# A change to a kernel

A Trainium2 kernel in raw Bass. Each change is traced through the code before it is run; then its result is given, and at the end why.

## The inputs

From the reference program:

~~~python
D_MODEL = 1024
BATCH = 1
SEQ = 512
DEPTH = 1
DEC_BATCH = 8
DEC_SEQ = 4
PAST_LEN = 4096
PAGE_SIZE = 128
D_CONV = D_MODEL // 2
D_ATTN = D_MODEL - D_CONV
HEAD_DIM = 64
N_HEADS = D_ATTN // HEAD_DIM
N_KV = 2
GQA_R = N_HEADS // N_KV
N_BR = 3
CONV_W = 3
BLK = 64
N_SEL = 16
WINDOW = 512
WIN_QB = 128
NW = WINDOW // WIN_QB
SEL_QC = 32
CMP_HID = HEAD_DIM
D_FF = ((8 * D_MODEL // 3) + 127) // 128 * 128
KV_W = 2 * N_KV * HEAD_DIM
D_IN = 3 * D_CONV + D_ATTN + 3 * KV_W + N_BR * N_HEADS
ALPHA = (2.0 * DEPTH) ** 0.25
BETA = (8.0 * DEPTH) ** -0.25
SCALE = HEAD_DIM ** -0.5
LN_EPS = 1e-5
NEG = -1e30
FORCE = 1e4
kernel_name = 'hybrid_shortconv_nsa_macaron_deepnorm_step'
_drawn_inputs = setup_inputs
def setup_inputs(seed: int = 0) -> dict:
    key = jax.random.key(seed)
    ks = iter(jax.random.split(key, 40))
    def nrm(shape, scale):
        return jax.random.normal(next(ks), shape, jnp.float32) * scale
    n_pages = PAST_LEN // PAGE_SIZE
    n_phys = (5 * DEC_BATCH * n_pages + 3) // 4
    win_rows = min(WINDOW, PAST_LEN)
    d = D_MODEL
    inp = {}
    inp['x_prompt'] = nrm((BATCH, SEQ, d), 1.0)
    inp['x_sample'] = nrm((DEC_BATCH, DEC_SEQ, d), 1.0)
    inp['cache_cmp_kv'] = nrm((DEPTH, n_phys, PAGE_SIZE, 2, N_KV, HEAD_DIM), 1.0)
    inp['cache_sel_kv'] = nrm((DEPTH, n_phys, PAGE_SIZE, 2, N_KV, HEAD_DIM), 1.0)
    inp['state_win_kv'] = nrm((DEPTH, DEC_BATCH, win_rows, 2, N_KV, HEAD_DIM), 1.0)
    inp['state_conv'] = nrm((DEPTH, DEC_BATCH, CONV_W - 1, D_CONV), 1.0)
    perm = jax.random.permutation(next(ks), n_phys)
    inp['page_table'] = perm[:DEC_BATCH * n_pages].reshape(DEC_BATCH, n_pages).astype(jnp.int32)
    inp['ffa_gate'] = nrm((DEPTH, d, D_FF), d ** -0.5)
    inp['ffa_up'] = nrm((DEPTH, d, D_FF), d ** -0.5)
    inp['ffa_down'] = nrm((DEPTH, D_FF, d), BETA * D_FF ** -0.5)
    inp['ln1_g'] = 1.0 + nrm((DEPTH, d), 0.02)
    inp['ln1_b'] = nrm((DEPTH, d), 0.02)
    inp['w_in'] = nrm((DEPTH, d, D_IN), d ** -0.5)
    inp['b_in'] = nrm((DEPTH, D_IN), 0.02)
    inp['w_conv'] = nrm((DEPTH, CONV_W, D_CONV), CONV_W ** -0.5)
    inp['cmp_w1'] = nrm((DEPTH, 2, BLK, HEAD_DIM, CMP_HID), (BLK * HEAD_DIM) ** -0.5)
    inp['cmp_w2'] = nrm((DEPTH, 2, CMP_HID, HEAD_DIM), CMP_HID ** -0.5)
    inp['cmp_pe'] = nrm((DEPTH, BLK, 2, HEAD_DIM), 0.1)
    inp['w_out'] = nrm((DEPTH, d, d), BETA * d ** -0.5)
    inp['ln2_g'] = 1.0 + nrm((DEPTH, d), 0.02)
    inp['ln2_b'] = nrm((DEPTH, d), 0.02)
    inp['ffb_gate'] = nrm((DEPTH, d, D_FF), d ** -0.5)
    inp['ffb_up'] = nrm((DEPTH, d, D_FF), d ** -0.5)
    inp['ffb_down'] = nrm((DEPTH, D_FF, d), BETA * D_FF ** -0.5)
    inp['ln3_g'] = 1.0 + nrm((DEPTH, d), 0.02)
    inp['ln3_b'] = nrm((DEPTH, d), 0.02)
    return inp
def setup_inputs(seed=0):
    import zlib
    import numpy as np
    out = dict(_drawn_inputs(seed))
    spreads = {}
    factors = {'cache_cmp_kv': 3.346,
     'cache_sel_kv': 5.694,
     'cmp_pe': 6.684,
     'ln2_g': 2.789,
     'ln2_b': 2.91,
     'ln3_g': 2.86,
     'ln3_b': 2.806}
    for name, (base, spread) in spreads.items():
        noise = np.random.default_rng([zlib.crc32(name.encode()), seed]).standard_normal(out[name].shape)
        drawn = base * np.exp(spread * noise) if base else spread * noise
        out[name] = __import__('jax').numpy.asarray(drawn.astype(out[name].dtype))
    for name, factor in factors.items():
        out[name] = (out[name] * factor).astype(out[name].dtype)
    return out
~~~

## The kernel

This version passes the check below. Parts that the changes do not touch are left out, as marked.

~~~python
from contextlib import ExitStack
import concourse.bass as bass
from concourse import mybir
F32 = mybir.dt.float32
F32R = mybir.dt.float32r
BF16 = mybir.dt.bfloat16
I32 = mybir.dt.int32
ALU = mybir.AluOpType
ACT = mybir.ActivationFunctionType
AX = mybir.AxisListType.X
DS = bass.ds
D = 1024
SEQ = 512
NB = 8
NQ = 4
NS = NB * NQ
T = SEQ + NS
HALF = T // 2
# ... lines 19 to 21 left out
FH = FT // 2
DC = 512
HD = 64
G = 2
R = 4
NH = G * R
BR = 3
BLK = 64
PAGE = 128
NPG = 32
NPHYS = 320
NBLK = NPG * 2
KVW = 256
# ... lines 35 to 48 left out
OFF_G = OFF_KV + 3 * KVW
# ... lines 50 to 53 left out
USES = {"ffa": (0, 0), "proj": (FT, FT), "out": (FT + 12, FT + 11), "ffb": (FT + 16, FT + 15)}
FILLS = {"ffa": (0, 0), "proj": (FT, FT), "out": (FT + 24, FT + 22), "ffb": (FT + 36, FT + 34)}
# ... lines 56 to 68 stand in the diff
C_REC = C_M1
C_F = 120
class Steps:
    def __init__(self, eng, sem):
        self.eng, self.sem, self.n, self.i = eng, sem, 0, None
# ... lines 74 to 77 left out
    def settle(self):
        if self.i is None:
            self.eng.wait_ge(self.sem, self.n)
        else:
            i, first, per, start = self.i
            self.eng.wait_ge(self.sem, (i - first) * per + self.n)
# ... lines 84 to 90 left out
def trunk(nc, x_prompt, x_sample, cache_cmp, cache_sel, state_win, state_conv, page_table,
# ... lines 92 to 95 left out
    with ctx:
        def sb(name, shape, dt=F32, stack=ctx):
            return stack.enter_context(nc.sbuf_tensor(name, shape, dt))
# ... lines 99 to 103 left out
        mean_w = sb("mean_w", [128, 128])
        eps = sb("eps", [128, 1])
        par = sb("par", [128, 96])
        x = sb("x", [128, KC, T])
        pages_sb = sb("pages_sb", [1, NB * NPG], I32)
# ... lines 109 to 115 stand in the diff
        new_mask = sb("new_mask", [128, 2, NS], BF16)
        qbd = sb("qbd", [128, NB, NS])
        qn = [sb(f"qn{n}", [128, NS]) for n in range(2)]
# ... lines 119 to 123 left out
        selneg = sb("selneg", [128, 2, NBLK], BF16)
# ... lines 125 to 131 left out
        w1p = sb("w1p", [128, 2, HD, HD], F32, up)
        up.close()
# ... lines 134 to 151 stand in the diff
        hl = sb("hl", [128, FH, T], F32R, ffn)
        draw = [sb(f"draw{n}", [128, FH, 128], F32, ffn) for n in range(2)]
# ... lines 154 to 207 left out
        ring = ExitStack()
        ghi = [sb(f"ghi{n}", [128, KC, 128], F32R, ring) for n in range(2)]
# ... lines 210 to 216 stand in the diff
        cb = sb("cb", [128, NB, 2, OB], F32, mid)
        pcs = sb("pcs", [128, 2, NBLK], F32, mid)
        pct = sb("pct", [64, 2, 128], F32, mid)
        imp = sb("imp", [128, 2, NBLK], F32, mid)
        rest = sb("rest", [128, 2, NBLK], F32, mid)
        gt = sb("gt", [128, 2, NBLK], F32, mid)
        eq = sb("eq", [128, 2, NBLK], F32, mid)
        pre = sb("pre", [128, 2, NBLK], F32, mid)
# ... lines 225 to 236 left out
        ps = ctx.enter_context(nc.psum_tensor("ps", [128, 8, 512], F32))
# ... lines 238 to 240 left out
        small_in_psum, par_ready = sem("small_in_psum"), sem("par_ready")
# ... lines 242 to 250 left out
        sq_ready, var_ready, std_ready = sem("sq_ready"), sem("var_ready"), sem("std_ready")
        scaled, normed, norm_hi, norm_lo = sem("scaled"), sem("normed"), sem("norm_hi"), sem("norm_lo")
# ... lines 253 to 261 stand in the diff
                 "dma_page1_pool", "hidx_in_psum", "pads_ready", "hid_operand_ready", "hidp_in_psum", "hidp_ready",
                 "kcp_in_psum", "kcp_ready", "rep_in_psum", "vbd_ready", "spt_in_psum", "spt_by_act", "spt_by_dve",
# ... lines 264 to 272 left out
        def count_from_one(eng, sems):
            for s in sems:
                eng.sem_inc(s, ONE)
        def page_loads(eng, dst, at, first, pool, landed):
            for j in range(0, UP, 8):
                _, numbers = nc.values_load_multi_w_load_instructions(
                    pages_sb[0:1, DS(first + j, 8)], engines=[eng.engine], min_val=0, max_val=NPHYS - 1,
                    skip_runtime_bounds_check_because="the DMA itself checks its bounds")
                for k, page in enumerate(numbers):
                    eng.dma_start(dst[:, DS(at + (j + k), 1), :], pool[0, DS(page, 1)].rearrange("o p c g d -> p o (c g d)")
# ... lines 283 to 293 stand in the diff
            rows.append((R_BC, b_in[0, 0:OFF_Q].rearrange("(a b) -> a b", b=128)))
            rows.append((R_BKV, b_in[0, OFF_KV:OFF_G].rearrange("(a b) -> a b", b=128)))
            rows.append((R_WC, w_conv[0].rearrange("i (a b) -> (i a) b", b=128)))
            for row, src in rows:
                sp.dma_start(prow[row:row + src.shape[0], :], src).then_inc(dma_par, 16)
            for g in range(G):
                sp.dma_start(prow[R_BQ:R_BQ + R, g * HD:g * HD + HD],
                             b_in[0, OFF_Q + g * R * HD:OFF_Q + (g + 1) * R * HD].rearrange("(r d) -> r d", d=HD)
# ... lines 302 to 325 stand in the diff
                    with sp.Fori(0, FH) as i:
                        for s, w in enumerate((gate, up)):
                            col = sp.snap((i + half * FH) * 128)
                            free = sp.snap(i + (USES[phase][s] + half * FH + ONE))
                            sp.wait_ge(w_lo[s], free)
                            sp.dma_start(graw[s][:], w[0].rearrange("(k p) f -> p k f", p=128)[:, :, DS(col, 128)]
                                         ).then_inc(dma_w[s], 16)
                    if n == 0 and half == 0:
                        sp.wait_ge(q["kc_in_psum"], GROUPS)
                    with sp.Fori(0, KC // 2) as i:
                        for s in range(2):
                            col = sp.snap((2 * i + s) * 128)
                            free = sp.snap(i + ((2 * n + half) * (KC // 2) + ONE))
                            sp.wait_ge(d_lo[s], free)
                            sp.dma_start(draw[s][:], down_w[0, half * FH * 128:(half + 1) * FH * 128, :].rearrange(
                                "(k p) f -> p k f", p=128)[:, :, DS(col, 128)]).then_inc(dma_d[s], 16)
            ffn_loads(0, ffa_gate, ffa_up, ffa_down)
            w_in_k = w_in[0].rearrange("(k p) f -> p k f", p=128)
            for t in range(NT):
                s = t % 2
                sp.wait_ge(w_lo[s], USES["proj"][s] + t // 2 + ONE)
                for part in range(2):
# ... lines 348 to 350 left out
                    else:
                        wide = BR * NH if t == NT - 1 else 128
# ... lines 353 to 357 left out
            for c in range(2):
                for h in range(2):
                    sp.dma_start(w1p[h * BLK:(h + 1) * BLK, c, :, :], cmp_w1[0, c]).then_inc(q["dma_cmp_w"], 16)
# ... lines 361 to 366 left out
            sp.dma_start(p_conv[0, 0], ctok[NS - 2:NS, 0, :]).then_inc(q["state_stored"], 16)
# ... lines 368 to 370 left out
            for j, (prompt, sample) in enumerate(((p_cmp, s_cmp), (p_sel, s_sel), (p_win, s_win))):
# ... lines 372 to 375 left out
                if j < 2:
                    sp.dma_start(sample[0].rearrange("n q c g d -> (n q) (c g d)"),
                                 kvtok[0:NS, QT, 2 * j:2 * j + 2, :]).then_inc(stored, 16)
# ... lines 379 to 384 left out
            def sample_loads(b, i):
                sp.dma_start(win[b][:], state_win[0, DS(i * 2 + b, 1)].rearrange("o (c p) k g d -> p (o c) (k g d)", p=128)
                             ).then_inc(q[f"dma_win{b}"], 16)
                with sp.Fori(0, 2 - b) as k:
                    page_loads(sp, pages[b], k * UP, k * UP + (i * 2 + b) * NPG, cache_sel, q[f"dma_page{b}"])
# ... lines 390 to 392 left out
            sample_loads(1, 0)
            sp.wait_ge(stored, 16 * n_stored)
# ... lines 395 to 401 stand in the diff
            for t in range(KC):
                s = t % 2
# ... lines 404 to 406 left out
                cols = slice(t * 128, (t + 1) * 128)
# ... lines 408 to 414 left out
            for t in range(QT + 1):
# ... lines 416 to 419 left out
                else:
                    sp.dma_start(y_sample.rearrange("n q d -> (n q) d"), yout[0:NS, t, :]).then_inc(stored, 16)
# ... lines 422 to 425 left out
        def _(pool):
            steps = Steps(pool, pool_step)
            pool.memset(prow, 0.0).then_inc(prow_clear, 1)
            steps(pool.memset(ident[:], 0.0))
# ... lines 430 to 438 stand in the diff
            steps(pool.memset(blk_neg[:], 0.0))
            steps(pool.memset(blk_ok[:], 1.0))
# ... lines 441 to 456 left out
            def residual(n):
                for k in range(KC):
                    pool.wait_ge(norm_lo, n * KC + k + 1)
                    pool.tensor_scalar(x[:, k, :], x[:, k, :], ALPHA, None, ALU.mult).then_inc(q["residual"], 1)
# ... lines 461 to 470 left out
            def taps(cols, source):
                for tap in (2, 1, 0):
                    for t in range(4):
# ... lines 474 to 479 left out
                        if tap < 2 and t % 2:
                            steps.settle()
                            for k in range(2):
                                z = zc[:, 8 + t - 1 + k, cols][:, first:]
                                steps(pool.tensor_tensor(z, z, tap_u[k][:, cols][:, first:], ALU.add))
                            steps.settle()
                    steps.settle()
            taps(slice(0, SEQ), lambda t, tap: (zc[:, 4 + t, 0:SEQ - (2 - tap)], 2 - tap))
            pool.wait_ge(q["gates_ready"], 1)
            taps(slice(SEQ, T), lambda t, tap: (sext[:, t, :, tap:tap + NQ], 0))
# ... lines 490 to 501 stand in the diff
        @block.tensor
        def _(pe):
            count_from_one(pe, (*d_used, q["s_pv0"], q["s_pv1"], q["pv"], q["s_scores"], q["s_probs_t"]))
            def product(out, hi, lo, xhi, xlo, chunks, parts=None, last_h=None):
                last = None
                for k in range(chunks):
                    if parts is not None:
                        pe.wait_ge(norm_lo, parts + k + 1)
# ... lines 510 to 520 left out
            nc.tensor.transpose(ps[:, 7, 0:128], prow, ident[:]).then_inc(small_in_psum, 1)
            pe.wait_ge(dma_x, 32)
            for k in range(KC):
                if k == 3:
                    pe.wait_ge(par_ready, 1)
                if k >= 4:
                    pe.wait_ge((q["x_by_act"], q["x_by_dve"])[k % 2], (k - 4) // 2 + 1)
                b = 2 * (k % 4)
                for t in range(QT):
                    nc.tensor.transpose(ps[:, b, t * 128:(t + 1) * 128], xin[:, t, k * 128:(k + 1) * 128], ident[:])
                nc.tensor.transpose(ps[:, b + 1, 0:NS], xin_s[:, k * 128:(k + 1) * 128],
                                    ident[0:NS, 0:NS]).then_inc(xt_in_psum, 1)
# ... lines 533 to 558 stand in the diff
                for half in range(2):
                    before = n * FT + half * FH
                    def tile(i, parts=None):
                        for s, (done, bank) in enumerate(((sg_ready, 0), (ht_ready, 2))):
                            pe.wait_ge(w_lo[s], i + (uses[s] + half * FH + 1) + ONE)
                            if parts is None:
                                pe.wait_ge(done, i + before + ONE)
                            product(ps[:, bank:bank + 2, :], ghi[s], glo[s], xh, xl, KC, parts if s == 0 else None
# ... lines 567 to 581 left out
            def norm_products(n):
                pe.wait_ge(csum_step, (KC + 1) * (n + 1))
                for h in range(2):
                    nc.tensor.matmul(ps[:, h, 0:HALF], mean_w[:], csum[:, h * HALF:(h + 1) * HALF],
                                     start=True, stop=True).then_inc(mean_ready, 1)
                for h in range(2):
                    for k in range(KC):
                        if k % 4 == 0:
                            pe.wait_ge(sq_ready, 4 * n + 2 * h + k // 4 + 1)
# ... lines 591 to 610 stand in the diff
            compressed(GROUPS - 1)
            pe.wait_ge(q["x_lo"], KC // 2)
            pe.wait_ge(q["kc_ready"], GROUPS)
# ... lines 614 to 644 left out
            pe.wait_ge(q["qbd_ready"], 1)
# ... lines 646 to 669 left out
            pe.wait_ge(q["pcs_ready"], 1)
# ... lines 671 to 674 left out
            last.then_inc(q["imp_in_psum"], 1)
            pe.wait_ge(q["dma_cmp_w"], 16 * 8)
            pe.wait_ge(q["hid_operand_ready"], 1)
            for d in range(0, HD, 4):
                for c in range(2):
                    for h in range(2):
                        part = slice(c * 64 + h * 32, c * 64 + h * 32 + 32)
# ... lines 682 to 685 left out
            pe.wait_ge(q["pct_ready"], 1)
# ... lines 687 to 699 left out
            pe.wait_ge(q["hidp_ready"], 1)
# ... lines 701 to 708 left out
            pe.wait_ge(q["pct_ready"], 1)
# ... lines 710 to 793 left out
            def keys_t(b, i, n):
                pe.wait_ge(q[f"dma_page{b}"], (i + 1) * ((2 - b) * UP * 16))
                if b == 1:
                    pe.wait_ge(q["dma_page1_pool"], (i + 1) * (UP * 16))
# ... lines 798 to 894 left out
        def _(act):
            count_from_one(act, (sg_ready, hh_ready, q["kt_by_act"], q["s_probs"], q["s_pt_act"]))
            def split_w(s, use, fills):
                act.wait_ge(dma_w[s], fills)
                act.wait_ge(w_used[s], use)
                act.activation(ghi[s][:], graw[s][:], ACT.Copy).then_inc(w_hi[s], 1)
            def split_d(s, use):
# ... lines 902 to 915 stand in the diff
                for half in range(2):
                    before = n * FT + half * FH
                    def copy_h(j):
                        act.wait_ge(ht_ready, j + (before + 1) + ONE)
                        act.activation(hh[:, DS(j, 1), :], ht[:], ACT.Copy).then_inc(hh_ready, 1)
# ... lines 921 to 940 left out
            def norm_scale(n):
# ... lines 942 to 949 left out
                for h in range(2):
                    hs = slice(h * HALF, (h + 1) * HALF)
                    act.wait_ge(var_ready, 2 * n + h + 1)
                    act.activation(rstd[:, hs], ps[:, 2 + h, 0:HALF], ACT.Sqrt, bias=eps[:]).then_inc(std_ready, 1)
                g, b = R_LN + 16 * n, R_LN + 16 * n + 8
                affine = lambda out, part, k: act.activation(out, part, ACT.Identity, scale=par[:, g + k:g + k + 1],
                                                             bias=par[:, b + k:b + k + 1])
# ... lines 957 to 961 left out
                else:
                    for h in range(2):
                        for k in range(KC):
                            if k % 4 == 0:
# ... lines 966 to 993 stand in the diff
                        act.activation(xh[:, k:k + 2, :], x[:, k:k + 2, :], ACT.Copy).then_inc(q["x_hi"], 1)
            act.wait_ge(q["kc_in_psum"], GROUPS)
# ... lines 996 to 999 left out
            def z_result(dst, col, s, i, func=ACT.Identity):
                act.wait_ge(w_used[s], i + (USES["proj"][s] + 1))
                act.activation(dst.rearrange("p o (h t) -> p (o h) t", h=2), ps[:, 2 * s:2 * s + 2, 0:HALF], func,
                               bias=par[:, DS(col, 1)]).then_inc(z_out[s], 1)
# ... lines 1004 to 1015 left out
            for nh in range(2):
                last = act.activation(pcs[:, nh, :], ps[:, 0, nh * NBLK:(nh + 1) * NBLK], ACT.Exp,
                                      bias=small[:, C_NCM + nh:C_NCM + nh + 1],
                                      accum_out=small[:, C_CSUM + nh:C_CSUM + nh + 1])
            last.then_inc(q["ecmp_ready"], 1)
            act.wait_ge(q["maxima_ready"], 2)
            for k in range(4):
                last = act.activation(pnew[:, k, :], ps[:, 1, k * NS:(k + 1) * NS], ACT.Exp,
                                      bias=small[:, C_NNM + k:C_NNM + k + 1],
                                      accum_out=small[:, C_NSUM + k:C_NSUM + k + 1])
# ... lines 1026 to 1032 stand in the diff
            act.activation(w_cmp, w_cmp, ACT.Exp).then_inc(q["ep_ready"], 1)
            act.wait_ge(q["op_in_psum"], 1)
            act.activation(po[:], ps[:, 4:8, :], ACT.Copy).then_inc(q["op_ready"], 1)
            units = [(t, br) for t in range(QT) for br in range(2)]
            U = len(units)
            def prompt_head(r):
                act.wait_ge(q["s_pv0"], r + ONE)
                act.wait_ge(q["s_pv1"], r + ONE)
                for j in range(U + 2):
# ... lines 1042 to 1048 left out
                    if j < U:
                        t, br = units[j]
                        act.wait_ge(q["negmax"], r * U + (j + 1))
                        for g in range(G):
                            col = 2 * j + g
# ... lines 1054 to 1071 left out
            def probs_t_s(b, i, n):
                act.wait_ge(q["s_probs_t"], n + 1 + ONE)
                act.activation(pwt[:, 4:8, :].rearrange("p k t -> p (k t)"), ps[:, 6, :], ACT.Copy)
                act.activation(pwt[:, 8, :], ps[:, 7, 256:384], ACT.Copy).then_inc(q["s_pt_act"], 1)
# ... lines 1076 to 1087 left out
            act.activation(xh[:, R:KC, :], yconv[:], ACT.Copy).then_inc(q["at_hi"], 1)
            act.wait_ge(q["o_added"], R)
            act.activation(xh[:, 0:R, 0:SEQ], po[:], ACT.Copy).then_inc(q["at_hi"], 1)
# ... lines 1091 to 1105 left out
            for t in range(QT + 1):
                w = 128 if t < QT else NS
                act.wait_ge(q["y_in_psum"], t + 1)
                act.activation(yout[0:w, t, 0:512], ps[0:w, 4 + 2 * (t % 2), :], ACT.Copy).then_inc(q["y_by_act"], 1)
        @block.vector
        def _(dve):
# ... lines 1112 to 1114 left out
                dve.wait_ge(w_hi[s], use + 1)
                dve.tensor_tensor(glo[s][:], graw[s][:], ghi[s][:].bitcast(F32), ALU.subtract).then_inc(w_lo[s], 1)
# ... lines 1117 to 1123 stand in the diff
            steps(dve.tensor_reduce(small[:, F:F + 32].rearrange("p (x q) -> p x q", q=NQ), by_head, AX, ALU.add))
            dve.tensor_reduce(fold[:], ident[:].rearrange("p (c r) -> p r c", c=CH), AX, ALU.add)
            steps.settle()
            dve.tensor_copy(same[:].rearrange("p (x r q) -> p x r q", r=R, q=NQ),
                            small[:, F:F + 32].rearrange("p (x o q) -> p x o q", o=1, q=NQ).broadcast_to([128, 8, R, NQ]))
            steps(dve.tensor_reduce(small[:, 0:NQ], ident[:, 0:NS].rearrange("p (x q) -> p q x", q=NQ), AX, ALU.add))
            steps(dve.tensor_reduce(small[:, 16:32].rearrange("p (n q) -> p n q", q=NQ),
                                    ident[:].rearrange("p (n x q) -> p n q x", n=4, q=NQ), AX, ALU.add))
# ... lines 1132 to 1138 left out
            for nh in range(2):
                last = dve.tensor_scalar(new_mask[:, nh, 16 * nh:16 * nh + 16], small[:, 32:48], -1.0, -NEG,
                                         ALU.add, ALU.mult)
            last.then_inc(q["masks_ready"], 1)
            dve.wait_ge(small_in_psum, 1)
            dve.tensor_copy(par[:], ps[:, 7, 0:96]).then_inc(par_ready, 1)
            for k in range(1, KC, 2):
                dve.wait_ge(xt_in_psum, k + 1)
# ... lines 1147 to 1176 stand in the diff
                    for j in range(KC // 2):
                        part = slice(2 * j, 2 * j + 2)
                        dve.wait_ge(q["x_hi"], j + 1)
                        dve.tensor_tensor(xl[:, part, :], x[:, part, :], xh[:, part, :].bitcast(F32), ALU.subtract
                                          ).then_inc(q["x_lo"], 1)
                        dve.wait_ge(q["x_lo"], j + 1)
                        steps(dve.tensor_scalar(x[:, part, :], x[:, part, :], ALPHA, None, ALU.mult))
                    steps.settle()
            def ffn_values(n):
                uses = USES[("ffa", "ffb")[n]]
                for half in range(2):
                    before = n * FT + half * FH
                    def gated(j):
# ... lines 1190 to 1193 left out
                        dve.tensor_tensor(ht[:].rearrange("p (h t) -> p h t", h=2), ps[:, 2:4, 0:HALF],
                                          sg[:].rearrange("p (h t) -> p h t", h=2), ALU.mult).then_inc(ht_ready, 1)
# ... lines 1196 to 1235 left out
            def norm_values(n):
# ... lines 1237 to 1246 left out
                for h in range(2):
# ... lines 1248 to 1250 left out
                    if n == 2:
                        steps.settle()
                        wide = rstd[:, hs].rearrange("p (o t) -> p o t", o=1).broadcast_to([128, 4, HALF])
                        for k in range(0, KC, 4):
                            dve.tensor_tensor(x[:, k:k + 4, hs], x[:, k:k + 4, hs], wide, ALU.mult).then_inc(scaled, 1)
                if n < 2:
# ... lines 1257 to 1262 left out
                    for k in range(KC):
                        dve.tensor_tensor(x[:, k, :], x[:, k, :], rstd[:], ALU.mult).then_inc(scaled, 1)
# ... lines 1265 to 1282 left out
            for h in range(2):
                rows = slice(h * BLK, (h + 1) * BLK)
# ... lines 1285 to 1299 left out
            last.then_inc(q["qbd_ready"], 1)
            dve.wait_ge(q["ctok_in_psum"], 1)
            dve.tensor_copy(ctok[:, 0, :], ps[0:NS, 2, :])
            dve.tensor_copy(ctok[:, 1, :], ps[0:NS, 3, :]).then_inc(q["ctok_ready"], 1)
# ... lines 1304 to 1310 left out
            dve.wait_ge(q["ecmp_ready"], 1)
            steps(dve.reciprocal(small[:, C_CSUM:C_CSUM + 2], small[:, C_CSUM:C_CSUM + 2]))
            steps.settle()
            for nh in range(2):
                last = dve.tensor_scalar(pcs[:, nh, :], pcs[:, nh, :], small[:, C_CSUM + nh:C_CSUM + nh + 1], None,
                                         ALU.mult)
            last.then_inc(q["pcs_ready"], 1)
            dve.wait_ge(q["gates_in_psum"], 1)
            dve.tensor_copy(gate_s[:].rearrange("p k n -> p (k n)"), ps[:, 2, 0:BR * R * NS])
            dve.tensor_copy(sext[:, :, :, 0:2], ps[:, 3, 128:192].rearrange("p (t n i) -> p t n i", t=4, i=2))
            steps(dve.tensor_copy(gate_p[:], ps[:, 3, 0:128].rearrange("p (t k) -> p t k", t=QT)[:, :, 0:BR * NH]))
            steps.settle()
            dve.engine_nop().then_inc(q["gates_ready"], 1)
# ... lines 1324 to 1331 stand in the diff
            both = range(2)
            cand = [imp[:, nh, mid_blocks] for nh in both]
# ... lines 1334 to 1378 left out
            dve.tensor_copy(pnt[:].rearrange("p k r -> p (k r)"), ps[0:NS, 1, :]).then_inc(q["pnewt_ready"], 1)
# ... lines 1380 to 1395 left out
            wide = mx.rearrange("p (x o) -> p x o", o=1).broadcast_to([128, 32, 8])
            steps(dve.tensor_reduce(mx, by_row, AX, ALU.max)); steps.settle()
            dve.tensor_tensor(by_row, by_row, wide, ALU.subtract).then_inc(q["sp_shifted"], 1)
# ... lines 1399 to 1408 left out
            dve.tensor_tensor(by_row, by_row, wide, ALU.mult).then_inc(q["pp_ready"], 1)
# ... lines 1410 to 1421 left out
            def prompt_head(r):
# ... lines 1423 to 1445 left out
                dve.tensor_tensor(po[:, DS(r, 1), :], ps[:, 6:7, :], po[:, DS(r, 1), :], ALU.add).then_inc(q["o_added"], 1)
# ... lines 1447 to 1501 left out
            dve.tensor_scalar(cbf[:, :, OB - 1], neg_all[:], 1.0 / CH, None, ALU.mult).then_inc(q["cb_scaled"], 1)
# ... lines 1503 to 1548 left out
            dve.tensor_tensor(out_o, out_o, sum_o[:, 2], ALU.add).then_inc(q["os_ready"], 1)
# ... lines 1550 to 1552 left out
            def add_out(t):
# ... lines 1554 to 1556 left out
                dve.tensor_tensor(xt, ps[:, 2 * s:2 * s + 2, 0:HALF], xt, ALU.add).then_inc(q["out_added"], 1)
                dve.wait_ge(q["out_added"], t + 1)
                dve.wait_ge(csum_step, KC + 1 + t + 1)
                dve.tensor_tensor(csum[:], x[:, t, :], csum[:], ALU.add).then_inc(csum_step, 1)
# ... lines 1561 to 1596 left out
~~~

## The check

Each version is built for the chip and then run in the instruction-level simulator with its race detector on. The run must end, and the outputs must be finite and agree with the reference within bounds. A version can fail by a data race, a semaphore race, a deadlock, NaN or inf, wrong values, a read of memory that it has not written, or a refusal by the build. The simulator fills memory that was never written with NaN and refuses most reads of bytes that still belong to an earlier tile.

## Change 1, to the kernel above

~~~diff
--- before.py
+++ after.py
@@ -56,13 +56,16 @@
 PER_FILL = {"ffa": 1, "proj": 2, "out": 3, "ffb": 1}
 NT = ZC + ZR
 UP = NPG // 2
-PARTS = ((0, 1, 2), (3, 4, 5), (6, 7, 8), (9, 10, 11), (15, 12, 13, 14))
-FIRST = (3, 0, 3, 0, 2)
-GROUPS = len(PARTS)
+BATCHES = ((0, 1), (2, 3), (4, 5), (6,), (7,))
+FIRST = (0, 4, 0, 4, 6)
+LANDED = ("dma_cpage0", "dma_cpage1", "dma_cpage0", "dma_cpage1", "dma_cpage2")
+GROUPS = len(BATCHES)
 PLACE = UP * KVW
 PLACES0 = 2 * KC * T - 2 * PLACE
-GW = 4 * 2 * UP
-SPAN = PLACES0 + 6 * PLACE + 2 * HD * 128 + 2 * 2 * G * GW
+W1_AT = PLACES0 + 8 * PLACE
+HID_AT = W1_AT + 2 * HD * HD
+HIDW = G * 2 * NBLK
+SPAN = HID_AT + 2 * HIDW
 ONE = 1
 C_NCM, C_CSUM, C_M1, C_M2, C_CNT, C_NNM, C_NSUM, C_PNM, C_PSUM = 0, 2, 4, 20, 36, 38, 42, 46, 62
 C_MX = 82
@@ -109,7 +112,7 @@
         kc_all = sb("kc_all", [128, NB, NBLK])
         vc_all = sb("vc_all", [64, NB, 128])
         w2 = sb("w2", [128, 2, HD])
-        hid_bias = sb("hid_bias", [128, 3])
+        hid_bias = sb("hid_bias", [128, 1])
         same = sb("same", [128, 128])
         fold = sb("fold", [128, NS])
         win_mask = sb("win_mask", [128, 128], BF16)
@@ -134,18 +137,15 @@
         first = ExitStack()
         span = sb("span", [128, SPAN], F32, first)
         first.close()
-        place = [span[:, PLACES0 + k * PLACE:PLACES0 + (k + 1) * PLACE] for k in range(6)]
-        cpages = [span[:, PLACES0 + at * PLACE:PLACES0 + (at + len(parts)) * PLACE].rearrange("p (a c) -> p a c", c=KVW)
-                  for at, parts in zip(FIRST, PARTS)]
-        xin = place[0].rearrange("p (t d) -> p t d", d=D)
-        w1 = span[:, PLACES0 + PLACE:PLACES0 + 3 * PLACE].rearrange("p (c d h) -> p c d h", c=2, d=HD)
-        prow = place[5][:, 0:128]
-        xin_s = place[5][0:NS, 128:128 + D]
-        at = PLACES0 + 6 * PLACE
-        wbd = span[:, at:at + 2 * HD * 2 * HD].rearrange("p (c d a h) -> p c d a h", c=2, d=HD, a=2)
-        at += 2 * HD * 2 * HD
-        hid = [span[:, at + k * 2 * G * GW:at + (k + 1) * 2 * G * GW].rearrange(
-            "p (c g u b) -> p c g u b", c=2, g=G, u=4) for k in range(2)]
+        place = [span[:, PLACES0 + k * PLACE:PLACES0 + (k + 1) * PLACE] for k in range(8)]
+        cpages = [span[:, PLACES0 + at * PLACE:PLACES0 + (at + 2 * len(batches)) * PLACE].rearrange(
+            "p (a c) -> p a c", c=KVW) for at, batches in zip(FIRST, BATCHES)]
+        xin = place[7].rearrange("p (t d) -> p t d", d=D)
+        prow = place[6][:, 0:128]
+        xin_s = place[6][0:NS, 128:128 + D]
+        w1 = span[:, W1_AT:HID_AT].rearrange("p (c d h) -> p c d h", c=2, d=HD)
+        hid = [span[:, HID_AT + k * HIDW:HID_AT + (k + 1) * HIDW].rearrange("p (g n b) -> p g n b", g=G, b=NBLK)
+               for k in range(2)]
         page0 = sb("page0", [128, 2 * KC * T])
         ffn = ExitStack()
         hh = sb("hh", [128, FH, T], F32R, ffn)
@@ -210,7 +210,6 @@
         glo = [sb(f"glo{n}", [128, KC, 128], F32R, ring) for n in range(2)]
         graw = [sb(f"graw{n}", [128, KC, 128], F32, ring) for n in range(2)]
         pe_sb = sb("pe_sb", [128, 2, HD], F32, ring)
-        pe_sum = sb("pe_sum", [128, 2, HD], F32, ring)
         ring.close()
         mid = ExitStack()
         po = sb("po", [128, R, SEQ], F32, mid)
@@ -253,9 +252,9 @@
         z_out = [sem("z_out0"), sem("z_out1")]
         tok_in_psum, tok_out = sem("tok_in_psum"), sem("tok_out")
         stored = sem("stored")
-        names = ("dma_first", "dma_cmp_w", "dma_cpage0", "dma_cpage1", "hid_in_psum", "hid_ready", "kc_in_psum",
-                 "kc_ready", "wbd_by_act", "wbd_by_dve", "zeros_ready", "x_by_act", "x_by_dve", "x_hi", "x_lo",
-                 "pe_summed", "bias_ready", "qbd_ready", "ecmp_ready", "pcs_ready", "imp_in_psum", "pct_ready",
+        names = ("dma_first", "dma_cmp_w", "dma_cpage0", "dma_cpage1", "dma_cpage2", "hid_in_psum", "hid_ready", "kc_in_psum",
+                 "kc_ready", "x_by_act", "x_by_dve", "x_hi", "x_lo",
+                 "pe_in_psum", "bias_ready", "qbd_ready", "ecmp_ready", "pcs_ready", "imp_in_psum", "pct_ready",
                  "ocs_in_psum", "ocs_ready", "sel_ready", "selt_in_psum", "selt_ready", "s_small_in_psum",
                  "maxima_ready", "pnew_ready", "pnewt_in_psum", "pnewt_ready", "onew_in_psum", "onew_ready",
                  "gates_in_psum", "gates_ready", "dma_conv", "u_ready", "conv_ready", "ctok_in_psum", "ctok_ready",
@@ -283,11 +282,18 @@
                                   ).then_inc(landed, 16)
         def group_loads(eng, g, k0, k1):
             with eng.Fori(k0, k1) as k:
-                page_loads(eng, cpages[g], k * UP, (k + (PARTS[g][k0] - k0)) * UP, cache_cmp, q[f"dma_cpage{g % 2}"])
+                page_loads(eng, cpages[g], k * UP, (k + 2 * BATCHES[g][0]) * UP, cache_cmp, q[LANDED[g]])
         @block.sync
         def _(sp):
+            sp.dma_start(pages_sb[:], page_table.rearrange("(a n) g -> a (n g)", a=1)).then_inc(q["dma_first"], 16)
             sp.dma_start(xin, x_prompt[0].rearrange("(t p) d -> p t d", p=128)).then_inc(dma_x, 16)
             sp.dma_start(xin_s, x_sample.rearrange("n q d -> (n q) d")).then_inc(dma_x, 16)
+            for h in range(2):
+                rows = slice(h * BLK, (h + 1) * BLK)
+                for c in range(2):
+                    sp.dma_start(w1[rows, c, :, :], cmp_w1[0, c]).then_inc(q["dma_cmp_w"], 16)
+                sp.dma_start(w2[rows, :, :], cmp_w2[0].rearrange("c h d -> h c d")).then_inc(q["dma_first"], 16)
+            sp.dma_start(pe_sb[0:BLK, :, :], cmp_pe[0]).then_inc(q["dma_first"], 16)
             sp.wait_ge(prow_clear, 1)
             rows = [(R_LN + 8 * n, a[0].rearrange("(a b) -> a b", b=128))
                     for n, a in enumerate((ln1_g, ln1_b, ln2_g, ln2_b, ln3_g, ln3_b))]
@@ -302,24 +308,15 @@
                              ).then_inc(dma_par, 16)
             sp.dma_start(prow[R_BG:R_BG + 1, 0:BR * NH],
                          b_in[0, OFF_G:OFF_G + BR * NH].rearrange("(a b) -> a b", a=1)).then_inc(dma_par, 16)
-            sp.dma_start(pages_sb[:], page_table.rearrange("(a n) g -> a (n g)", a=1)).then_inc(q["dma_first"], 16)
-            for h in range(2):
-                rows = slice(h * BLK, (h + 1) * BLK)
-                for c in range(2):
-                    sp.dma_start(w1[rows, c, :, :], cmp_w1[0, c]).then_inc(q["dma_cmp_w"], 16)
-                sp.dma_start(w2[rows, :, :], cmp_w2[0].rearrange("c h d -> h c d")).then_inc(q["dma_first"], 16)
-                sp.dma_start(pe_sb[rows, :, :], cmp_pe[0]).then_inc(q["dma_first"], 16)
-            sp.wait_ge(q["dma_first"], 16 * 5)
-            group_loads(sp, 0, 0, 2)
-            sp.wait_ge(q["pe_summed"], 1)
+            sp.wait_ge(q["dma_first"], 16 * 4)
+            group_loads(sp, 0, 2, 4)
+            sp.wait_ge(par_ready, 1)
             sp.wait_ge(q["x_by_act"], KC // 2)
             sp.wait_ge(q["x_by_dve"], KC // 2)
             group_loads(sp, 1, 0, 2)
             for g in range(2, GROUPS):
-                sp.wait_ge(q["hid_in_psum"], g - 1)
-                group_loads(sp, g, len(PARTS[g]) - 3, len(PARTS[g]) - 1)
-            sp.wait_ge(q["hid_in_psum"], GROUPS - 1)
-            group_loads(sp, GROUPS - 1, 0, 1)
+                sp.wait_ge(q["hid_in_psum"], min(g - 1, 2))
+                group_loads(sp, g, 0, len(BATCHES[g]))
             def ffn_loads(n, gate, up, down_w):
                 phase = ("ffa", "ffb")[n]
                 for half in range(2):
@@ -395,7 +392,7 @@
             with sp.Fori(1, NB // 2) as i:
                 for b in range(2):
                     free = sp.snap(i + ONE)
-                    sp.wait_ge(q["dma_first"], 16 * 5)
+                    sp.wait_ge(q["dma_first"], 16 * 4)
                     sp.wait_ge(q[f"s_pv{b}"], free)
                     sample_loads(b, i)
             w_o = w_out[0]
@@ -430,9 +427,6 @@
             steps(pool.memset(causal[:], 0.0))
             pool.memset(mean_w[:], 1.0 / D).then_inc(const_ready, 1)
             pool.memset(eps[:], EPS).then_inc(const_ready, 1)
-            pool.memset(wbd[:, 1], 0.0).then_inc(q["zeros_ready"], 1)
-            for tile in hid:
-                pool.memset(tile, 0.0).then_inc(q["zeros_ready"], 1)
             for tile in (qbd, win_mask):
                 pool.memset(tile[:], 0.0)
             pool.memset(new_mask[:], NEG)
@@ -490,12 +484,12 @@
             pool.tensor_tensor(yconv[:], zc[:, 0:4, :], zc[:, 8:12, :], ALU.mult).then_inc(q["conv_ready"], 1)
             pool.wait_ge(q["hidp_in_psum"], 1)
             pool.memset(qs[:], 0.0).then_inc(q["pads_ready"], 1)
-            pool.wait_ge(q["dma_first"], 16 * 5)
+            pool.wait_ge(q["dma_first"], 16 * 4)
             pool.wait_ge(q["conv_ready"], 1)
             page_loads(pool, pages[1], UP, NPG + UP, cache_sel, q["dma_page1_pool"])
             with pool.Fori(1, NB // 2) as i:
                 free = pool.snap(i + ONE)
-                pool.wait_ge(q["dma_first"], 16 * 5)
+                pool.wait_ge(q["dma_first"], 16 * 4)
                 pool.wait_ge(q["s_pv1"], free)
                 page_loads(pool, pages[1], UP, i * (2 * NPG) + (NPG + UP), cache_sel, q["dma_page1_pool"])
             residual(1)
@@ -533,26 +527,28 @@
             def hidden_cached(g):
                 if g >= 2:
                     pe.wait_ge(q["hid_ready"], g - 1)
-                pe.wait_ge(q[f"dma_cpage{g % 2}"], sum(len(PARTS[k]) for k in range(g % 2, g + 1, 2)) * UP * 16)
+                wide = len(BATCHES[g]) * NPG * G
+                pe.wait_ge(q[LANDED[g]], sum(len(BATCHES[k]) for k in range(g + 1) if LANDED[k] == LANDED[g]) * NPG * 16)
                 for d in range(HD):
-                    for c in range(2):
-                        col = c * 128 + d
+                    for h, c in ((0, 0), (1, 1), (0, 1), (1, 0)):
+                        rows, col = slice(h * BLK, (h + 1) * BLK), c * 128 + d
                         last = nc.tensor.matmul(
-                            ps[:, 2 * (g % 2) + c, 0:len(PARTS[g]) * UP * G], wbd[:, c, d, :, :].rearrange("p a h -> p (a h)"),
-                            cpages[g][:, :, col:col + HD + 1:HD], start=(d == 0), stop=(d == HD - 1))
+                            ps[c * HD:(c + 1) * HD, 2 * (g % 2) + h, 0:wide], w1[rows, c, d, :],
+                            cpages[g][rows, :, col:col + HD + 1:HD].rearrange("p a g -> p g a"),
+                            start=(d == 0), stop=(d == HD - 1))
                 last.then_inc(q["hid_in_psum"], 1)
             def compressed(p):
                 pe.wait_ge(q["hid_ready"], p + 1)
                 if p >= 2:
                     pe.wait_ge(q["kc_ready"], p - 1)
+                many = len(BATCHES[p])
                 for g in range(G):
-                    nc.tensor.matmul(ps[g * HD:(g + 1) * HD, 4 + p % 2, 0:32 * len(PARTS[p])], w2[:, 0, :],
-                                     hid[p % 2][:, 0, g, 0:len(PARTS[p]), :].rearrange("p u b -> p (u b)"), start=True, stop=True)
-                for k, part in enumerate(PARTS[p]):
-                    rows = slice(part % 2 * 32, part % 2 * 32 + 32)
+                    nc.tensor.matmul(ps[g * HD:(g + 1) * HD, 4 + p % 2, 0:NBLK * many], w2[0:HD, 0, :],
+                                     hid[p % 2][0:HD, g, 0:many, :].rearrange("p n b -> p (n b)"), start=True, stop=True)
+                for k in range(many):
                     for g in range(G):
-                        last = nc.tensor.matmul(ps[rows, 6 + p % 2, k * 128 + g * HD:k * 128 + (g + 1) * HD],
-                                                hid[p % 2][:, 1, g, k, :], w2[:, 1, :], start=True, stop=True)
+                        last = nc.tensor.matmul(ps[0:NBLK, 6 + p % 2, k * 128 + g * HD:k * 128 + (g + 1) * HD],
+                                                hid[p % 2][HD:128, g, k, :], w2[HD:128, 1, :], start=True, stop=True)
                 last.then_inc(q["kc_in_psum"], 1)
             def ffn_products(n):
                 uses = USES[("ffa", "ffb")[n]]
@@ -591,20 +587,16 @@
                         last = nc.tensor.matmul(ps[:, 2 + h, 0:HALF], mean_w[:], sq[:, k, h * HALF:(h + 1) * HALF],
                                                 start=(k == 0), stop=(k == KC - 1))
                     last.then_inc(var_ready, 1)
-            pe.wait_ge(q["dma_first"], 16 * 5)
+            pe.wait_ge(q["dma_first"], 16 * 4)
+            pe.wait_ge(q["dma_cmp_w"], 16 * 4)
             pe.wait_ge(q["x_by_act"], KC // 2)
             pe.wait_ge(q["x_by_dve"], KC // 2)
-            pe.wait_ge(q["pe_summed"], 1)
-            for c in range(2):
-                for h in range(2):
-                    rows = slice(h * HD, (h + 1) * HD)
-                    last = nc.tensor.matmul(ps[rows, 7, c:c + 1], pe_sum[rows, c, :], mean_w[rows, 0:1],
-                                            start=True, stop=True)
-            last.then_inc(small_in_psum, 1)
-            pe.wait_ge(q["wbd_by_act"], 1)
-            pe.wait_ge(q["wbd_by_dve"], 1)
+            for d in range(HD):
+                for c in range(2):
+                    last = nc.tensor.matmul(ps[c * HD:(c + 1) * HD, 7, 0:1], w1[0:BLK, c, d, :], pe_sb[0:BLK, c, d:d + 1],
+                                            start=(d == 0), stop=(d == HD - 1))
+            last.then_inc(q["pe_in_psum"], 1)
             hidden_cached(0)
-            pe.wait_ge(q["bias_ready"], 1)
             for g in range(1, GROUPS):
                 hidden_cached(g)
                 compressed(g - 1)
@@ -902,14 +894,13 @@
                 act.wait_ge(dma_d[s], use * 16 + 16)
                 act.wait_ge(d_used[s], use + ONE)
                 act.activation(dhi[s][:], draw[s][:], ACT.Copy).then_inc(d_hi[s], 1)
+            act.wait_ge(q["dma_first"], 16 * 4)
+            group_loads(act, 0, 0, 2)
             for k in range(0, KC, 2):
                 act.wait_ge(xt_in_psum, k + 1)
                 b = 2 * (k % 4)
                 act.activation(x[:, k, 0:SEQ], ps[:, b, :], ACT.Copy)
                 act.activation(x[:, k, SEQ:T], ps[:, b + 1, 0:NS], ACT.Copy).then_inc(q["x_by_act"], 1)
-            act.wait_ge(q["dma_cmp_w"], 16 * 4)
-            act.wait_ge(q["zeros_ready"], 4)
-            act.activation(wbd[BLK:128, :, :, 1, :], w1[BLK:128], ACT.Copy).then_inc(q["wbd_by_act"], 1)
             def ffn_gates(n):
                 phase = ("ffa", "ffb")[n]
                 uses, fills = USES[phase], FILLS[phase]
@@ -966,28 +957,25 @@
                                 act.wait_ge(scaled, KC * n + 2 * h + k // 4 + 1)
                             part = x[:, k, h * HALF:(h + 1) * HALF]
                             affine(part, part, k).then_inc(normed, 1)
-            act.wait_ge(q["dma_first"], 16 * 5)
+            act.wait_ge(par_ready, 1)
             act.wait_ge(q["x_by_act"], KC // 2)
             act.wait_ge(q["x_by_dve"], KC // 2)
-            group_loads(act, 0, 2, 3)
-            act.wait_ge(q["pe_summed"], 1)
-            group_loads(act, 1, 2, 3)
+            group_loads(act, 1, 2, 4)
             act.wait_ge(q["bias_ready"], 1)
             for p in range(GROUPS):
                 act.wait_ge(q["hid_in_psum"], p + 1)
                 if p >= 2:
                     act.wait_ge(q["kc_in_psum"], p - 1)
-                for c in range(2):
-                    for h in range(2):
-                        rows = slice(h * HD, (h + 1) * HD)
-                        for g in range(G):
-                            last = act.activation(
-                                hid[p % 2][rows, c, g, 0:len(PARTS[p]), h * UP:(h + 1) * UP],
-                                ps[rows, 2 * (p % 2) + c, 0:32 * len(PARTS[p])].rearrange("p (u a g) -> p g u a", a=UP, g=G)[:, g],
-                                ACT.Silu, bias=hid_bias[rows, c:c + 1])
+                many = len(BATCHES[p])
+                for h in range(2):
+                    last = act.activation(
+                        hid[p % 2].rearrange("p g n (a h) -> p g n a h", h=2)[:, :, 0:many, :, h],
+                        ps[:, 2 * (p % 2) + h, 0:many * NPG * G].rearrange("p (g n a) -> p g n a", g=G, a=NPG),
+                        ACT.Silu, bias=hid_bias[:])
                 last.then_inc(q["hid_ready"], 1)
-                if p + 2 < GROUPS:
-                    group_loads(act, p + 2, len(PARTS[p + 2]) - 1, len(PARTS[p + 2]))
+                for g in range(2, GROUPS):
+                    if min(g - 1, 2) == p + 1:
+                        group_loads(act, g, len(BATCHES[g]), 2 * len(BATCHES[g]))
                 if p == GROUPS - 2:
                     act.wait_ge(q["x_by_dve"], KC // 2)
                     for k in range(0, KC, 2):
@@ -1026,7 +1014,7 @@
             last.then_inc(q["pnew_ready"], 1)
             act.wait_ge(q["hidp_in_psum"], 1)
             act.activation(hidp[:].rearrange("p h a g -> p (h a g)"), ps[:, 7, 0:2 * QT * G], ACT.Silu,
-                           bias=hid_bias[:, 2:3]).then_inc(q["hidp_ready"], 1)
+                           bias=hid_bias[:]).then_inc(q["hidp_ready"], 1)
             act.wait_ge(q["spt_in_psum"], 1)
             act.activation(spt[:, 0, :], ps[:, 2, :], ACT.Copy).then_inc(q["spt_by_act"], 1)
             act.wait_ge(q["sp_shifted"], 1)
@@ -1117,7 +1105,6 @@
             def split_d(s, use):
                 dve.wait_ge(d_hi[s], use + 1)
                 dve.tensor_tensor(dlo[s][:], draw[s][:], dhi[s][:].bitcast(F32), ALU.subtract).then_inc(d_lo[s], 1)
-            dve.memset(wbd[:, 0], 0.0).then_inc(q["zeros_ready"], 1)
             dve.wait_ge(const_ready, 6)
             F = C_F
             by_head = ident[:].rearrange("p (x r q) -> p x q r", r=R, q=NQ)
@@ -1147,30 +1134,14 @@
                 b = 2 * (k % 4)
                 dve.tensor_copy(x[:, k, 0:SEQ], ps[:, b, :])
                 dve.tensor_copy(x[:, k, SEQ:T], ps[:, b + 1, 0:NS]).then_inc(q["x_by_dve"], 1)
-            dve.wait_ge(q["dma_cmp_w"], 16 * 4)
-            dve.wait_ge(q["zeros_ready"], 4)
-            dve.tensor_copy(wbd[0:BLK, :, :, 0, :], w1[0:BLK]).then_inc(q["wbd_by_dve"], 1)
-            dve.wait_ge(q["dma_first"], 16 * 5)
-            dve.wait_ge(q["wbd_by_dve"], 1)
-            dve.wait_ge(q["wbd_by_act"], 1)
-            steps(dve.tensor_tensor(w1, w1, pe_sb[:].rearrange("p c (d o) -> p c d o", o=1).broadcast_to(
-                [128, 2, HD, HD]), ALU.mult)); steps.settle()
-            for c in range(2):
-                last = dve.tensor_reduce(pe_sum[:, c, :], w1[:, c].rearrange("p d h -> p h d"), AX, ALU.add)
-            last.then_inc(q["pe_summed"], 1)
-            dve.wait_ge(small_in_psum, 2)
-            dve.tensor_scalar(hid_bias[:, 0:2], ps[:, 7, 0:2], float(D), None, ALU.mult)
-            dve.tensor_scalar(hid_bias[0:HD, 2:3], ps[0:HD, 7, 0:1], float(D), None, ALU.mult)
-            dve.tensor_scalar(hid_bias[HD:128, 2:3], ps[HD:128, 7, 1:2], float(D), None, ALU.mult
-                              ).then_inc(q["bias_ready"], 1)
+            dve.wait_ge(q["pe_in_psum"], 1)
+            dve.tensor_copy(hid_bias[:], ps[:, 7, 0:1]).then_inc(q["bias_ready"], 1)
             for p in range(GROUPS):
                 dve.wait_ge(q["kc_in_psum"], p + 1)
-                for k, n in enumerate(PARTS[p]):
-                    n, part = divmod(n, 2)
-                    rows = slice(part * 32, part * 32 + 32)
-                    dve.tensor_copy(kc_all[:, n, rows], ps[:, 4 + p % 2, k * 32:(k + 1) * 32])
-                    last = dve.tensor_copy(vc_all[rows, n, :], ps[rows, 6 + p % 2, k * 128:(k + 1) * 128])
-                last.then_inc(q["kc_ready"], 1)
+                n, many = BATCHES[p][0], len(BATCHES[p])
+                dve.tensor_copy(kc_all[:, n:n + many, :].rearrange("p n b -> p (n b)"), ps[:, 4 + p % 2, 0:many * NBLK])
+                dve.tensor_copy(vc_all[:, n:n + many, :].rearrange("p n d -> p (n d)"),
+                                ps[0:NBLK, 6 + p % 2, 0:many * 128]).then_inc(q["kc_ready"], 1)
                 if p == GROUPS - 3:
                     dve.wait_ge(q["x_by_act"], KC // 2)
                     dve.wait_ge(q["x_by_dve"], KC // 2)
@@ -1324,8 +1295,7 @@
             dve.wait_ge(q["imp_in_psum"], 1)
             dve.tensor_copy(pct[:].rearrange("p n r -> p (n r)"), ps[0:NBLK, 5, 0:256]).then_inc(q["pct_ready"], 1)
             for nh in range(2):
-                steps(dve.tensor_copy(imp[:, nh, :].rearrange("p (j a h) -> p j h a", j=2, h=2),
-                                      ps[:, 4, nh * NBLK:(nh + 1) * NBLK].rearrange("p (j h a) -> p j h a", j=2, h=2)))
+                steps(dve.tensor_copy(imp[:, nh, :], ps[:, 4, nh * NBLK:(nh + 1) * NBLK]))
             steps.settle()
             mid_blocks = slice(1, NBLK - 1)
             picks = N_SEL - 3
~~~

### Trace

1. The diff, in order.
- Constants: five groups by batch, (0,1),(2,3),(4,5),(6),(7), at places 0, 4, 0, 4, 6; `LANDED` adds `dma_cpage2`; new `W1_AT`, `HID_AT`, `HIDW`, `SPAN`.
- `hid_bias` goes from 3 columns to 1; `pe_sum` goes.
- `span` is carved into 8 places, `w1` and two `hid`; `wbd` goes. `xin` moves to place 7, `prow` and `xin_s` to place 6.
- Semaphores: `zeros_ready`, `wbd_by_*` and `pe_summed` go; `pe_in_psum` and `dma_cpage2` come.
- SP: constant loads come first, `dma_first` totals 4 DMAs, and group loads have new gates. Pool loses its zero fills.
- PE: hidden products use `w1` directly in 64-row halves; the compressed and bias products are new.
- ACT: group 0 loads come earlier, the Silu gets a new layout, and later loads are regrouped.
- DVE: the bias becomes a copy, the `kc_all`/`vc_all` copies are whole, and `imp` loses its permutation.

2. Space. PLACE = 16*256 = 4096 and PLACES0 = 2*8*544 - 8192 = 512. The new SPAN is 512 + 32768 + 8192 + 512 = 41984 words. The old one was 512 + 24576 + 16384 + 1024 = 42496. The span shrinks, and so do `ring` and `hid_bias`. No growth.

3. `dma_first`. `pages_sb` gives one, `w2` two and `pe_sb` one, so 64. All printed waits say `16 * 4`. `dma_cmp_w` gets four for `w1`, matching PE's 64, and the later 128 needs the `w1p` loads, which come behind the projection loads' `w_lo` waits and so long after PE's first wait. Could SP block before issuing these? They precede `sp.wait_ge(prow_clear, 1)`, so ACT's early wait on 64 is met.

4. Group loads. For group 0, ACT takes k = 0,1 and SP k = 2,3, `at` = k*16 in a 64-page buffer. Group 1 starts at (k+4)*16 = page entry 64, which is batch 2. Group 2: SP k 0..1, ACT 2..3. Group 3: SP k=0, ACT k=1, first entry 12*16 = 192 = batch 6. Group 4 starts at 224. Thresholds: `dma_cpage0` is 2*32*16 = 1024, then 2048; `dma_cpage1` is 1024, then 1536; `dma_cpage2` is 512. Can increments of two groups mix on one semaphore? Group 2 is issued after `hid_in_psum` 1, which follows PE's wait for 1024. Group 3 is issued after 2, which follows the 1024 of group 1. Groups 3 and 4 fly together but on different semaphores. That respects the Trainium skill's DMA page, which warns about two DMAs in flight sharing one count.

5. Do group loads overwrite live bytes? Group 0 fills places 0 to 3, while `xin`, `prow` and `xin_s` are in 6 and 7. Group 1 fills 4 to 7. Both issuers wait `par_ready` (DVE copied the transposed `prow`) and both `x_by_*` at 4, so every transpose of `xin` and `xin_s` is done. Group 2 reuses 0 to 3 after group 0's products. Group 3 (4,5) and group 4 (6,7) follow `hid_in_psum` 2, group 1's end. `prow` (columns 0:128) and `xin_s` (from 128) are disjoint. ACT issues group 2 at p=0 and groups 3 and 4 at p=1, since `min(g - 1, 2)` is 1, 2, 2.

6. SP now passes to `ffn_loads` after `hid_in_psum` 2 instead of 4. Could `graw` land on live span bytes? Its address depends on omitted lines. In the passing kernel its first fill, free under `w_lo` with ONE, could run while group 4 still used places 2 to 5, `wbd` and `hid`, that is everything from word 8704 to the span's end. `page0` fills 0 to 8704 below `ffn` and `ring`. So `graw` lay outside the old span, and the new end is lower. The `draw` fill waits `kc_in_psum` GROUPS, which follows every hidden product and every `hid` read. Closed.

7. The activation split writes `xh` at p = 3, after `hid_in_psum` 4. If `xh` and `xl` lie in `page0`, they cover places 0 and 1, last used by group 2, finished at count 3. DVE writes `xl` only after `x_hi`. Places 6 and 7 lie above. Closed.

8. Hidden products. `w1[rows, c, d, :]` is 64 tokens by 64; moving is `cpages[g][rows, :, col:col+65:64]`, largest col 191, end 256, in range. Reordered it is (g, a), width 2*64 = 128 or 2*32 = 64. Output partitions are c*64, bank 2*(g%2)+h. The Trainium skill's PSUM page says different row tiles may not write one bank × quadrant together. Row tile 0 (h=0) always writes the even bank, row tile 64 the odd one. Does `start` at d=0 of c=1 clear c=0? The same page gives the zero region as bank × written quadrants; c=0 is quadrants 0,1 and c=1 is 2,3. No.

9. Bias. For each c, 64 products accumulate `w1[0:BLK, c, d, :]` against `pe_sb[0:BLK, c, d:d+1]` into bank 7 column 0, partitions c*64. That equals the sum over token and d of w1 times pe. The D factor went with `mean_w`. Bank 7 held `par` and x chunks; both were read before `x_by_dve` 4, which PE awaits. The next writer is `compressed(1)`, behind `hid_ready` 2, which is behind `bias_ready`. The single column has c=0 below and c=1 above, exactly the former column 2 that `hidp` uses.

10. Silu. Output is `hid` (g, n, a, h) at fixed h; input is `(g n a)` with a=32, matching step 8's order. Block index is 2*page+h, natural. Four dimensions, partition included. For many=1, only n=0 is written and only n=0 is read, so the missing memset leaves nothing unwritten in use. `hid[p%2]` is rewritten at p>=2 after `kc_in_psum` p-1.

11. Compressed. Keys: rows 0:64, row tile 0, banks 4/5, width 64*many. Values: rows 64:128, row tile 64, banks 6/7, out partitions 0:64. The row tiles keep separate banks. `w2` has both halves loaded, with c in the middle axis. DVE copies `[128, many*64]` and `[64, many*128]` into contiguous batches, all 8 covered. Bank reuse waits `kc_ready` p-1.

12. Block order. Keys, values, `pcs` and `pct` all take natural order, so `imp` needs no permutation. `mid_blocks` still means 1..62. Consistent.

13. Could the engines lock? PE does hidden 3 (`hid_ready` 2), compressed 2, hidden 4 (`hid_ready` 3), compressed 3 (`hid_ready` 4, `kc_ready` 2). DVE at p=2 gives `kc_ready` 3, then waits for `x_hi`. ACT at p=3 needs `hid_in_psum` 4 and `kc_in_psum` 2, both met before that, and supplies it. Then compressed 4 needs `kc_ready` 3, already given. No cycle. The removed PE wait on `bias_ready` is implied by `hid_ready` 1. `small_in_psum` now reaches 1, and the only printed wait wants 1.

14. Weighing. No fault was found in order, shape, arithmetic or space. The riskiest new access is the group 1 load over `prow`, `xin_s` and `xin`, closed by `sp.wait_ge(par_ready, 1)` and its ACT twin with the two `x_by_*` waits. Next is the earlier `graw` fill, closed by the smaller span. The remaining doubt is in omitted lines. The forecast is a pass.

Verdict before the run: it passes the check (chance of passing: 85 in 100).

### Result

The version passed the check. It also gave the right result on a Trainium2 chip.

## Why change 1 passed

A near version failed with a semaphore race:

~~~text
SemaphoreRace: Activation (I-8033) increments semaphore 148:dma_cpage0 from 2048 to 2064 and is not ordered after PE (I-3466)'s wait for it >= 2048, which can be met by Activation (I-7632) (incremented it to 1040), SP (I-708) (incremented it to 1056), Activation (I-7647) (incremented it to 1072), SP (I-723) (incremented it to 1088), Activation (I-7662) (incremented it to 1104), SP (I-738) (incremented it to 1120), Activation (I-7677) (incremented it to 1136), SP (I-753) (incremented it to 1152), Activation (I-7692) (incremented it to 1168), SP (I-768) (incremented it to 1184), Activation (I-7707) (incremented it to 1200), SP (I-783) (incremented it to 1216), Activation (I-7722) (incremented  [cut]
~~~

From that version to this one:

~~~diff
--- before.py
+++ after.py
@@ -59,4 +59,5 @@
 BATCHES = ((0, 1), (2, 3), (4, 5), (6,), (7,))
 FIRST = (0, 4, 0, 4, 6)
+LANDED = ("dma_cpage0", "dma_cpage1", "dma_cpage0", "dma_cpage1", "dma_cpage2")
 GROUPS = len(BATCHES)
 PLACE = UP * KVW
@@ -252,5 +253,5 @@
         tok_in_psum, tok_out = sem("tok_in_psum"), sem("tok_out")
         stored = sem("stored")
-        names = ("dma_first", "dma_cmp_w", "dma_cpage0", "dma_cpage1", "hid_in_psum", "hid_ready", "kc_in_psum",
+        names = ("dma_first", "dma_cmp_w", "dma_cpage0", "dma_cpage1", "dma_cpage2", "hid_in_psum", "hid_ready", "kc_in_psum",
                  "kc_ready", "x_by_act", "x_by_dve", "x_hi", "x_lo",
                  "pe_in_psum", "bias_ready", "qbd_ready", "ecmp_ready", "pcs_ready", "imp_in_psum", "pct_ready",
@@ -282,5 +283,5 @@
         def group_loads(eng, g, k0, k1):
             with eng.Fori(k0, k1) as k:
-                page_loads(eng, cpages[g], k * UP, (k + 2 * BATCHES[g][0]) * UP, cache_cmp, q[f"dma_cpage{g % 2}"])
+                page_loads(eng, cpages[g], k * UP, (k + 2 * BATCHES[g][0]) * UP, cache_cmp, q[LANDED[g]])
         @block.sync
         def _(sp):
@@ -528,5 +529,5 @@
                     pe.wait_ge(q["hid_ready"], g - 1)
                 wide = len(BATCHES[g]) * NPG * G
-                pe.wait_ge(q[f"dma_cpage{g % 2}"], sum(len(BATCHES[k]) for k in range(g % 2, g + 1, 2)) * NPG * 16)
+                pe.wait_ge(q[LANDED[g]], sum(len(BATCHES[k]) for k in range(g + 1) if LANDED[k] == LANDED[g]) * NPG * 16)
                 for d in range(HD):
                     for h, c in ((0, 0), (1, 1), (0, 1), (1, 0)):
~~~

The easiest break is the early release of group 4. Both loaders gate group `g` on `min(g - 1, 2)`, so group 4 may start at `hid_in_psum` 2, when group 1's products end. That comes before PE's wait for group 2, which stands later in `hidden_cached(2)`. Groups 2 and 4 can therefore be in flight together.

In the near version both used `dma_cpage0` through `g % 2`. Groups 0 and 2 bring it to 1024 + 1024 = 2048, and PE (I-3466) waits for exactly that. The message says Activation (I-8033) raises it from 2048 to 2064 unordered after that wait. By the gates and the total, I-8033 is likely a group 4 load. The DMA skill page gives the hazard: with two DMAs in flight on one semaphore, the later one's completions can fill the count before the earlier data has landed.

Here `LANDED` puts group 4 alone on `dma_cpage2`, with a wait for 512. Each shared semaphore is now ordered. Group 2 starts at `hid_in_psum` 1, after PE passed group 0's wait for 1024 on `dma_cpage0`. Group 3 starts at 2, after PE passed group 1's wait for 1024 on `dma_cpage1`.

The rule comes from the message and that page; the gates come from the code.

The trace in hindsight. The forecast was right. Step 4 decided it: it asked whether two groups can mix on one semaphore, recounted the thresholds 1024, 2048, 1536 and 512, and found the orders that protect groups 2 and 3. It named groups 3 and 4 as flying together but not groups 2 and 4, the pair behind the near version's race, and step 14 ranked other accesses as riskier. Steps 6 and 7 rested on left-out placement lines for `graw`, `xh` and `xl`; step 6 inferred `graw`'s place from the earlier pass. The simulator pass settles these doubts, and the right result on the chip agrees for that run. Whether the near version reads early on a chip: not run.

To carry over. When loads are released earlier and several groups share a completion semaphore, check for each group that it starts only after the consumer has passed its wait for the previous group on that same semaphore, or after all the increments which that wait counts; otherwise give it its own.
